# A change to a kernel

A Trainium2 kernel in raw Bass. Each change is traced through the code before it is run; then its result is given, and at the end why.

## The inputs

From the reference program:

~~~python
D_MODEL = 1024
BATCH = 1
SEQ = 256
DEPTH = 2
D_FF = 2816
GDN_HEADS = 8
GDN_DK = 128
GDN_DV = 128
CONV_K = 4
CHUNK = 64
MLA_HEADS = 8
Q_LORA = 384
KV_LORA = 256
QK_NOPE = 128
QK_ROPE = 64
V_HEAD = 128
ROPE_THETA = 10000.0
Q_BLOCK = 128
EPS = 1e-6
N_MOD = 9
GDN_QK = GDN_HEADS * GDN_DK
GDN_V = GDN_HEADS * GDN_DV
GDN_CONV_C = 2 * GDN_QK + GDN_V
MLA_QK = QK_NOPE + QK_ROPE
IN_SIZES = (GDN_CONV_C, GDN_V, GDN_HEADS, GDN_HEADS, Q_LORA, KV_LORA, QK_ROPE, D_MODEL, D_MODEL)
N_IN = GDN_CONV_C + GDN_V + 2 * GDN_HEADS + Q_LORA + KV_LORA + QK_ROPE + 2 * D_MODEL
GRID_W = 64
CTX_LEN = 256
N_MIXERS = 3
SSD_D_INNER = 2 * D_MODEL
SSD_HEAD_DIM = 64
SSD_N_HEADS = SSD_D_INNER // SSD_HEAD_DIM
SSD_N_GROUPS = 4
SSD_D_STATE = 128
SSD_CONV_W = 5
SSD_CHUNK = 128
SSD_GN = SSD_N_GROUPS * SSD_D_STATE
SSD_CONV_DIM = SSD_D_INNER + 2 * SSD_GN
SSD_IN_DIM = SSD_D_INNER + SSD_CONV_DIM + 2 * SSD_N_HEADS
POOL_WINDOWS = (2, 4, 8, 16)
POOL_GROUPS = 4
HY_ORDER = 2
def setup_inputs(seed=0):
    out = dict(first_inputs(seed))
    for name, value in second_inputs(seed + 1).items():
        if name != "x":
            out[name + "_2"] = value
    return out
def setup_inputs(seed=0):
    import zlib
    import numpy as np
    out = dict(_drawn_inputs(seed))
    spreads = {}
    factors = {'ada_b': 2.724,
     'mla_q_lat_gain': 8.0,
     'mla_kv_lat_gain': 4.514,
     'mla_q_norm': 8.0,
     'mla_k_norm': 8.0,
     'ctx_2': 3.927,
     'c_ctx_2': 3.368,
     'ssd_conv_b_2': 8.0,
     'ssd_d_2': 6.351,
     'ssd_norm_g_2': 13.66,
     'pool_b_2': 33.154,
     'pool_scale_2': 7.406}
    for name, (base, spread) in spreads.items():
        noise = np.random.default_rng([zlib.crc32(name.encode()), seed]).standard_normal(out[name].shape)
        drawn = base * np.exp(spread * noise) if base else spread * noise
        out[name] = __import__('jax').numpy.asarray(drawn.astype(out[name].dtype))
    for name, factor in factors.items():
        out[name] = (out[name] * factor).astype(out[name].dtype)
    return out
~~~

## The kernel

This version passes the check below. Parts that the changes do not touch are left out, as marked.

~~~python
import math
from contextlib import ExitStack
import numpy as np
import concourse.bass as bass
from concourse import mybir
from concourse.alu_op_type import AluOpType as ALU
ACT = mybir.ActivationFunctionType
F32, F32R, I32 = mybir.dt.float32, mybir.dt.float32r, mybir.dt.int32
AX = mybir.AxisListType
P = 128
T = 256
D = 1024
KD = D // P
FT = 2816 // P
EPS = 1e-6
N_MOD = 9
DEPTH = 2
UNIT = 8
SLOTS = 8
# ... lines 20 to 26 stand in the diff
LEVELS = 5
HALF = P // 2
PAIRS = GROUP // 2
MERGES = PAIRS * (LEVELS + 1)
GROWN = PAIRS * (LEVELS + 2)
NEG = -1.0e30
SH = 32
ROWS = 2 * SH
N_X, N_BC = 16, 4
SW_RING = 6
Z_BANKS = (4, 7)
TINY = 1.0e-30
Q_TILES, K_TILES = 8, 8
LAT_Q, LAT_KV = 3, 2
ROPE = 64
ATTN_AHEAD = 3
SCALE = 192.0 ** -0.5
CONST = {}
_at = 0
for _name, _n in (
    ("ident", P), ("ones", P), ("eps", 1), ("neg", 3 * P), ("first_t", HALF), ("eye", HALF), ("masks", LEVELS * HALF), ("rot", P),
    ("attn", 3 * P), ("inv_freq", 1), ("row", 31), ("row_0", 31), ("row_1", 31), ("half_0", 1), ("half_1", 1), ("q_scale", 1), ("lat_scale", 1), ("pick2", ROWS),
):
    CONST[_name] = (_at, _n)
    _at += _n
N_CONST = _at
N_FIRST = sum(CONST["eps"])
PAR1 = {}
_at = 0
for _name, _n in (
    ("ada_b", N_MOD * KD), ("gain", 3 * KD), ("conv", 24 * 4), ("out_gain", 1), ("lat_gain", 5),
    ("q_norm", 2), ("k_norm", 2), ("a_log", 1), ("dt_bias", 1),
):
    PAR1[_name] = (_at, _n)
    _at += _n
N_PAR1 = _at
PAR2 = {}
_at = 0
for _name, _n in (
    ("ada_b", N_MOD * KD), ("gain", 3 * KD), ("conv", 24 * 5), ("conv_b", 24), ("d_skip", 16), ("norm_g", 16),
    ("a_log", 1), ("dt_bias", 1), ("pool_b", KD), ("pool_scale", KD), ("final_g", KD),
):
    PAR2[_name] = (_at, _n)
    _at += _n
N_PAR2 = _at
WINDOWS = (2, 4, 8, 16)
GRID_W = 64
def constants():
# ... lines 75 to 134 left out
    for at, v in parts:
        c[at : at + v.shape[0], 0] = v
    return c
def first_mix_units(w_in, q_up, kv_up, branch_a, branch_b, w_out):
    at = np.cumsum([0, 3072, 1024, 8, 8, 384, 256, 64, 1024, 1024])
    part = [w_in[:, a:b] for a, b in zip(at[:-1], at[1:])]
    qkv, z, b_raw, a_raw, q_lat, kv_lat, k_pe, gate_a, gate_b = part
    pad = lambda n: np.zeros((D, n), np.float32)
    ba = np.concatenate([b_raw, pad(24), a_raw, pad(88)], 1)
    proj = np.concatenate([qkv, ba, q_lat, kv_lat, k_pe, k_pe, z], 1)
    out = [by_tile(proj)]
    q = q_up.reshape(384, HEADS, 192)
    q = np.concatenate([q[:, :, :P].reshape(384, -1), q[:, :, P:].reshape(384, -1)], 1)
    q = tiles(np.concatenate([q, np.zeros((P, q.shape[1]), np.float32)], 0))
    out.append(q.transpose(1, 0, 2, 3).reshape(6, 8, P, P).transpose(0, 2, 1, 3))
    kv = kv_up.reshape(256, HEADS, 256)
    k = tiles(kv[:, :, :P].reshape(256, -1)).transpose(1, 0, 2, 3).reshape(2, 8, P, P)
    out.append(k.transpose(0, 2, 1, 3))
    out.append(by_row(kv[:, :, P:].reshape(256, -1)))
    gate_b, branch_a, branch_b = by_tile(gate_b), by_tile(branch_a), by_tile(branch_b)
    kinds = dict(a=branch_a, b=branch_b, g=gate_b)
    gates = np.stack([kinds[kind][m] for kind, m in GATE_UNITS])
    out += [by_tile(gate_a), gates, by_tile(w_out)]
    return out
EARLY_A = 4
GATE_UNITS = [("a", _m) for _m in range(EARLY_A)] + [("g", 0), ("g", 1)]
for _m in range(KD):
    GATE_UNITS += [("a", _m)] * (_m >= EARLY_A) + [("b", _m)] + ([("g", _m + 2)] if _m + 2 < KD else [])
def y_steps(kind, m):
    done = [unit for unit in GATE_UNITS if unit[0] != "g"]
    return done.index((kind, m)) + 1
def ssd_in_units(w_in, context):
    xbc = w_in[:, 2048:5120][:, : (20 if context else 24) * P]
    dt = np.concatenate([w_in[:, 5120:5184], np.zeros((D, P - 64), np.float32)], 1)
    xs, bc = xbc[:, : N_X * P], xbc[:, N_X * P :]
    return [by_tile(np.concatenate([bc, dt, xs], 1))]
def ssd_out_units(w_in, w_out):
    out = tiles(w_out).reshape(4, 4, 4, 2, P, P).transpose(0, 2, 3, 1, 4, 5).reshape(KD * 2, UNIT, P, P)
    return [by_tile(w_in[:, :2048]), out.transpose(0, 2, 1, 3)]
def pool_units(w):
    w = w.reshape(4, 2, P, 2, P).transpose(0, 3, 1, 2, 4)
    return [w.reshape(2, UNIT, P, P).transpose(0, 2, 1, 3)]
def ada_tiles(w):
    return w.T.reshape(-1, P, D)
class Stage:
    def __init__(self, kind, block, layer, n=0, on_ctx=False, n_conv=0, vec=0, n_vec=3, ada0=0, ada_n=0,
                 gate_add=0.0, gate_scale=None, what=None, ada_units=ADA_UNITS, late_gate=False):
        self.kind, self.block, self.layer = kind, block, layer
        self.n = n
        self.on_ctx = on_ctx
        self.n_conv = n_conv
        self.vec, self.ada0, self.ada_n = vec, ada0, ada_n
        self.n_vec = n_vec
        self.gate_add, self.gate_scale = gate_add, gate_scale
        self.what = what
        self.ada_units = ada_units
# ... lines 191 to 197 stand in the diff
        if self.block == 1:
            at, n = PAR1[name]
            return p.par1[:, self.layer, at : at + n]
        at, n = PAR2[name]
        return p.par2[:, self.layer, at : at + n]
    def at(self, name):
        return self.base.get(name, 0)
UNITS = {"ffn": 2 * FT + FT, "project": 39, "up": 10, "attn": KD, "gates": 32, "mix": N_X, "ssd_out": N_X, "pool": 2}
def units_of(st):
# ... lines 207 to 212 stand in the diff
    if kind == "prep":
        n = dict(mod_prep=st.n_vec)
# ... lines 215 to 221 stand in the diff
        n = dict(proj_out=39, conv_step=2 * 24, conv_done=24, act_done=24, sq_done=16, sums_done=1,
                 inv_step=2, inv_ready=2, o_root=2, len_row=16, normed=16, conv_pad=4,
                 gdn_step=4, rows_ready=3, cols_ready=1, gate_fn=6, cols_done=1)
    if kind == "gdn":
        n = dict(gdn_step=2 * PAIRS, cols_ready=1, exp_cum=1, rows_done=8,
                 kb_ready=8, exponent_ready=16, row_exp=8, decay_ready=8, pairs_done=8, pairs_used=16, sq_done=8,
                 inv_grown=2 * GROWN, turned_done=8, turned_used=8, first_turned=2 * PAIRS, conv_pad=1,
                 first_both=4 * PAIRS, lp_done=2 * MERGES, lq_done=2 * MERGES, new_ready=2 * MERGES, wu_done=8,
                 v0_ready=8, state_done=8, state_ready=8, v1_done=8, v1_ready=8, o_done=8,
                 out_ready=8, sums_done=1, inv_step=2, o_inv=1, o_sq=8, o_root=2, len_row=8, o_gated=8, oa_ready=8)
    if kind == "up":
        n = dict(lat_sq=6, up_out=20, up_summed=20, up_sq=20, lat_sum=1, lat_ready=5, lat_var=2,
                 lat_root=1, lat_rows=2, lat_scaled=5, lat_rounded=5, rope_in=5, rope_out=5, rope_step=10, rope_turned=5,
                 rinv_rows=2, values_out=4, head_var=4, cols_done=1, cols_ready=2)
    if kind == "attn":
        n = dict(head_rinv=8, head_normed=8, masked=8, scored=8, weighed=8, weights_out=8, weights_turned=8, ob_out=8,
                 mixed=8, max_ready=8, exped=8, den_ready=8, gate_act=KD, o_rounded=4, o_split=4)
    if kind == "gates":
        n = dict(gate_act=KD, y_step=16, o_split=1, o_rounded=1, y_split=3, y_rounded=3, y_ready=8, x_ready=8)
    if kind == "ssd_in":
        k = st.n_conv
        n = dict(sturned=10 if st.on_ctx else 8, sturn_out=10 if st.on_ctx else 8, cols_done=1, cols_ready=1)
        n |= dict(xw_ready=16, state_sum=8, state_out=8) if st.on_ctx else dict(tables_rounded=1, cb_done=4, cb_out=4)
        n |= dict(proj_out=k + 1, conv_step=3 * k, conv_done=k, act_done=k, conv_pad=4,
                 gate_fn=5 if st.on_ctx else 6, dt_step=6 if st.on_ctx else 7, dt_ready=1 if st.on_ctx else 2)
    if kind == "mix":
        n = dict(tables_rounded=1, g_row=64, sx_exp=64, g_exp=64,
                 c_dec=64, sw_ready=64, sy_part=32, sy_out=16, gate_act=16, sz_made=16, sz_gated=16, sz_sq=16, sz_added=12)
    if kind == "ssd_out":
        n = dict(sz_summed=3, sz_var=4, o_root=2, len_row=4, gy_scaled=16, mix_rounded=16, mix_split=16, x_ready=8)
    if kind == "pool":
# ... lines 253 to 259 stand in the diff
            n |= dict(c_row_full=16, c_row_ready=1)
    if st.late_gate:
        n |= dict(mod_prep=2)
    return n
def plan_of(stages):
    base, unit, tile = {}, 0, 0
    for st in stages:
        st.base = dict(base)
        st.unit0 = unit
        tile += st.ada_n
        unit += units_of(st)
        for name, k in signals(st).items():
            base[name] = base.get(name, 0) + k
    return unit, tile, base
class Program:
    def __init__(self, nc, ctx, stages, dram):
        self.nc, self.stages, self.dram = nc, stages, dram
        self.n_units, self.n_ada, self.total = plan_of(stages)
        self.ctx = ctx
        sb = lambda name, shape, dt=F32: ctx.enter_context(nc.sbuf_tensor(name, shape, dt))
        self.w_lo = self.over("w_lo", 0, [P, SLOTS, UNIT, P], F32R)
        self.raw = sb("raw", [P, SLOTS, UNIT * P])
        self.w_hi = sb("w_hi", [P, SLOTS, UNIT, P], F32R)
        self.ada_w = sb("ada_w", [P, ADA_SLOTS, D])
        self.ada_raw = sb("ada_raw", [P, self.n_ada])
        self.x = sb("x", [P, KD, T])
        self.h_hi = sb("h_hi", [P, KD, T], F32R)
        self.h_lo = sb("h_lo", [P, KD, T], F32R)
        self.tmp = sb("tmp", [P, KD, T])
        self.sq_sum = self.tmp[:, 4]
        self.sq_part = self.tmp[:, 5:7]
        self.c_row = self.tmp[:, 0:4].rearrange("p m n -> p (m n)")
        self.rinv = sb("rinv", [P, T])
        self.var = sb("var", [P, T])
        self.mean = sb("mean", [P, 2])
        self.root = sb("root", [P, 2])
        self.table = sb("table", [P, 1])
        self.const = sb("const", [P, N_CONST])
        self.ident_r = self.over("ident_r", 0, [P, P], F32R)
        self.par1 = sb("par1", [P, DEPTH, N_PAR1])
        self.par2 = sb("par2", [P, DEPTH, N_PAR2])
        self.pick_r = sb("pick_r", [P, ROWS], F32R)
        self.len_parts = self.over("len_parts", 0, [P, T], F32R)
        self.scols = sb("scols", [P, 2, 2, 64])
        self.mod = sb("mod", [P, N_MOD, KD])
        self.mod_a = sb("mod_a", [P, 3, KD])
        self.mod_g = sb("mod_g", [P, 3, KD])
        self.row_parts = self.over("row_parts", 0, [P, T], F32R)
# ... lines 308 to 322 left out
        self.qkv = self.over("qkv", 0, [P, 24, T])
# ... lines 324 to 366 left out
        self.c_exp = self.tmp[:, 0:4]
        self.sz_sums = self.tmp[:, 4:8]
# ... lines 369 to 381 left out
        self.positions = self.tmp[:, 4].bitcast(I32)
        self.angle = self.tmp[:, 5]
        self.inv_h = self.tmp[:, 0:GROUP].rearrange("p i (b c n) -> p i b c n", b=2, c=2)
        self.inv_t = self.tmp[:, GROUP : 2 * GROUP]
# ... lines 386 to 390 left out
        self.psum = ctx.enter_context(nc.psum_tensor("psum", [P, 8, 512], F32))
        self.sem = {}
# ... lines 393 to 407 left out
        at, n = CONST[name]
        return self.const[:, at : at + n]
    def pick(self, name, t):
        at = CONST[name][0]
# ... lines 412 to 422 left out
def groups(eng, n, per, body):
    whole = n // per
    for c in range(per):
        body(0, c)
    if whole > 1:
        with eng.Fori(1, whole) as g:
            for c in range(per):
                body(g, c)
    for c in range(n - whole * per):
        body(whole, c)
# ... lines 433 to 453 left out
def load_units(p, sp, late):
# ... lines 455 to 463 left out
    for to, src in late:
# ... lines 465 to 476 left out
def first_pair(p, pe, st, outs):
# ... lines 478 to 480 left out
    for b, out in enumerate(halves):
        pe.wait_ge(p.sem["lo_ready"], u0 + b + 1)
        for k in range(UNIT):
            if b == 0:
                pe.wait_ge(p.sem["h_rounded"], a("h_rounded") - KD + k + 1)
# ... lines 486 to 489 left out
    for b, out in enumerate(halves):
        for k in range(UNIT):
            if b == 0:
                pe.wait_ge(p.sem["h_ready"], a("h_ready") - KD + k + 1)
# ... lines 494 to 520 left out
            split_hi(p, act, HEAD_SPLITS.index(s))
def head_vector(p, dve, st, first):
    dve.wait_ge(p.sem["head_row_ready"], 1)
    for s in range(st.ada_n):
        ada_dot(p, dve, s, p.head_row[:])
        if s == 5:
            dve.wait_ge(p.sem["loaded"], p.n_loads)
            last_square(p, dve, first)
        if s == 12:
            root_vector(p, dve, first)
        if s in HEAD_SPLITS:
            split_lo(p, dve, HEAD_SPLITS.index(s))
def ada_by(st, unit):
    return st.ada0 + min(unit, st.ada_units) * st.ada_n // st.ada_units
def prep_vector(p, dve, st):
    v, n, prep = p.nc.vector, st.n, st.at("mod_prep")
    k = st.n_vec * KD
    dve.wait_ge(p.sem["ada_summed"], st.ada0 + 3 * n * KD + k)
    raw = p.ada_raw[:, st.ada0 + 3 * n * KD : st.ada0 + 3 * n * KD + k]
    mod = p.mod[:, 3 * n : 3 * n + st.n_vec]
    v.tensor_tensor(
        mod.rearrange("p v m -> p (v m)"), raw, st.par(p, "ada_b")[:, 3 * n * KD : 3 * n * KD + k], ALU.add
    ).then_inc(p.sem["mod_prep"], 1)
    dve.wait_ge(p.sem["mod_prep"], prep + 1)
    v.scalar_tensor_tensor(
        p.mod_a[:, n], mod[:, 1], 1.0, st.par(p, "gain")[:, n * KD : n * KD + KD], ALU.add, ALU.mult
    ).then_inc(p.sem["mod_prep"], 1)
    if st.n_vec == 3:
        v.tensor_scalar(p.mod_g[:, n], mod[:, 2], st.gate_add, st.gate_scale[n], ALU.add, ALU.mult).then_inc(
            p.sem["mod_prep"], 1)
    dve.wait_ge(p.sem["mod_prep"], prep + st.n_vec)
def late_gate(p, dve, st):
    v, n, done = p.nc.vector, st.n, st.at("mod_prep")
    at = (3 * n + 2) * KD
    dve.wait_ge(p.sem["ada_summed"], at + KD)
    v.tensor_tensor(
        p.mod[:, 3 * n + 2], p.ada_raw[:, at : at + KD], st.par(p, "ada_b")[:, at : at + KD], ALU.add
    ).then_inc(p.sem["mod_prep"], 1)
    dve.wait_ge(p.sem["mod_prep"], done + 1)
    v.tensor_scalar(p.mod_g[:, n], p.mod[:, 3 * n + 2], st.gate_add, st.gate_scale[n], ALU.add, ALU.mult).then_inc(
        p.sem["mod_prep"], 1)
    dve.wait_ge(p.sem["mod_prep"], done + 2)
def norm_gpsimd(p, pool, st):
    a, x, mult = st.at, st.x(p), ALU.mult
    if st.unit0 and not st.gathered:
        pool.wait_ge(p.sem["ada_summed"], a("ada_summed"))
    if a("h_ready"):
        pool.wait_ge(p.sem["h_ready"], a("h_ready"))
# ... lines 569 to 575 stand in the diff
        p.nc.gpsimd.tensor_tensor(to, x[:, m], x[:, m], mult).then_inc(p.sem["sq_ready"], 1)
        step += 1
        if st.gathered and m:
            pool.wait_ge(p.sem["sq_ready"], step)
            p.nc.gpsimd.tensor_tensor(p.sq_sum, p.sq_sum, to, ALU.add).then_inc(p.sem["sq_ready"], 1)
            step += 1
def last_square(p, dve, st):
    a, x, m = st.at, st.x(p), KD - 1
    if st.on_ctx:
        dve.wait_ge(p.sem["fetched"], 16)
    if st.unit0:
        dve.wait_ge(p.sem["ada_summed"], a("ada_summed"))
    if a("h_ready"):
        dve.wait_ge(p.sem["h_ready"], a("h_ready"))
    if a("x_ready"):
        dve.wait_ge(p.sem["x_ready"], a("x_ready"))
    p.nc.vector.tensor_tensor(p.tmp[:, m], x[:, m], x[:, m], ALU.mult).then_inc(p.sem["last_sq"], 1)
def norm_tensor(p, pe, st):
    a, mm, ones = st.at, p.nc.tensor.matmul, p.c("ones")[:, 0:1]
# ... lines 595 to 604 stand in the diff
            ins = mm(p.psum[:, 2, c : c + 1], sq[:, c * P : c * P + P], ones, start=m == 0 and c == 0,
                     stop=m == len(squares), skip_group_check=True)
    ins.then_inc(p.sem["sum_done"], 1)
    pe.wait_ge(p.sem["norm_step"], a("norm_step") + 1)
    for c in range(2):
        ins = mm(p.psum[:, 3, c * P : c * P + P], p.root[:, c : c + 1].to_broadcast([P, P]), p.c("ident"),
# ... lines 611 to 622 stand in the diff
    if st.unit0:
        split_hi(p, act, st.unit0 + AHEAD)
        root_scalar(p, act, st)
    if st.whole:
        return
    for m in range(KD):
        act.wait_ge(p.sem["scaled"], a("scaled") + m + 1)
        p.nc.scalar.activation(
            p.h_hi[:, m], p.tmp[:, m], ACT.Identity, bias=p.mod[:, 3 * st.n, m : m + 1]
        ).then_inc(p.sem["h_rounded"], 1)
    for s in range(AHEAD + 1 if st.unit0 else len(HEAD_SPLITS), AHEAD + 2):
        split_hi(p, act, st.unit0 + s)
def lead(p, dve, st):
    nxt = st.norm
    if nxt.kind == "norm":
        prep_vector(p, dve, nxt.prep)
        split_lo(p, dve, nxt.unit0 + AHEAD)
    nxt.led = True
def norm_vector(p, dve, st):
    nc, a, x = p.nc, st.at, st.x(p)
    if not st.unit0:
        prep_vector(p, dve, st.prep)
    else:
        last_square(p, dve, st)
        if st.prepped:
            split_lo(p, dve, st.behind.unit0 + AHEAD + 1)
        if not st.led:
            split_lo(p, dve, st.unit0 + AHEAD)
        if not st.led and not st.prepped:
            prep_vector(p, dve, st.prep)
        root_vector(p, dve, st)
    dve.wait_ge(p.sem["rinv_ready"], a("rinv_ready") + 1)
    for m in range(KD):
        nc.vector.scalar_tensor_tensor(
            p.tmp[:, m], x[:, m], p.mod_a[:, st.n, m : m + 1], p.psum[:, 3, 0:T], ALU.mult, ALU.mult
        ).then_inc(p.sem["scaled"], 1)
    if st.whole:
        return
    for m in range(KD):
        norm_lo(p, dve, st, m)
    for s in range(AHEAD + 1 if st.unit0 else len(HEAD_SPLITS), AHEAD + 2):
        split_lo(p, dve, st.unit0 + s)
def norm_lo(p, dve, st, m):
    dve.wait_ge(p.sem["h_rounded"], st.at("h_rounded") + m + 1)
    p.nc.vector.scalar_tensor_tensor(
        p.h_lo[:, m], p.tmp[:, m], p.mod[:, 3 * st.n, m : m + 1], p.h_hi[:, m].bitcast(F32), ALU.add, ALU.subtract
    ).then_inc(p.sem["h_ready"], 1)
def ffn_tensor(p, pe, st):
# ... lines 671 to 689 left out
    for m in range(KD):
        if m >= 4:
            pe.wait_ge(p.sem["x_ready"], a("x_ready") + m - 3)
# ... lines 693 to 703 left out
def ffn_scalar(p, act, st):
    a, u0, nc = st.at, st.unit0, p.nc
    if st.ada_n:
        act.wait_ge(p.sem["h_ready"], a("h_ready"))
# ... lines 708 to 727 left out
def ffn_vector(p, dve, st):
# ... lines 729 to 754 left out
    for j in range(FT):
# ... lines 756 to 758 left out
        for m, end in enumerate(ends):
            if j == min(end + 1, FT - 1):
# ... lines 761 to 766 left out
                ).then_inc(p.sem["x_ready"], 1)
# ... lines 768 to 770 left out
def project_tensor(p, pe, st):
# ... lines 772 to 783 left out
    for t in range(8, 39):
# ... lines 785 to 790 left out
        for h in lengths_at(t):
# ... lines 792 to 794 left out
        if t == FIRST_ROWS:
            pe.wait_ge(p.sem["normed"], a("normed") + 16)
# ... lines 797 to 803 left out
LENGTH_BANKS = (2, 3, 6)
def lengths_at(t):
    h = 3 * (t - FIRST_LENGTH)
    return range(max(h, 0), max(min(h + 3, 16), 0))
# ... lines 808 to 817 left out
def length_row(p, pe, st, t):
    if t == 0:
        pe.wait_ge(p.sem["inv_ready"], st.at("inv_ready") + 2)
    if t >= 3:
        pe.wait_ge(p.sem["normed"], st.at("normed") + t - 2)
    p.nc.tensor.matmul(
        p.psum[:, LENGTH_BANKS[t % 3], 0:T], p.pick_r[:, t : t + 1].to_broadcast([P, P]), p.len_parts[:],
        start=True, stop=True).then_inc(p.sem["len_row"], 1)
def project_scalar(p, act, st):
    a, u0, nc = st.at, st.unit0, p.nc
    w = st.par(p, "conv").rearrange("p (t j) -> p t j", j=4)
    if st.layer == 0:
        act.wait_ge(p.sem["h_ready"], a("h_ready"))
# ... lines 831 to 834 left out
    def head(g, c):
# ... lines 836 to 842 left out
        nc.scalar.activation(p.qkv[:, t], raw, ACT.Copy, scale=w[:, t, 3:4])
# ... lines 844 to 847 left out
    def silu(g, c):
# ... lines 849 to 851 left out
        nc.scalar.activation(p.qkv[:, t], p.qkv[:, t], ACT.Silu).then_inc(p.sem["act_done"], 1)
# ... lines 853 to 875 left out
    soft, fn = p.soft[32 : 32 + HEADS], a("gate_fn")
    act.wait_ge(p.sem["proj_out"], a("proj_out") + 25)
    f(p.rows[0:HEADS], ba[0:HEADS], ACT.Tanh, scale=0.5).then_inc(p.sem["gate_fn"], 1)
    f(p.exp_a[32 : 32 + HEADS], st.par(p, "a_log")[32 : 32 + HEADS], ACT.Exp).then_inc(p.sem["gate_fn"], 1)
    f(soft, ba[32 : 32 + HEADS], ACT.Abs, bias=dt_bias).then_inc(p.sem["gate_fn"], 1)
    act.wait_ge(p.sem["gate_fn"], fn + 3)
    f(soft, soft, ACT.Exp, scale=-1.0).then_inc(p.sem["gate_fn"], 1)
    act.wait_ge(p.sem["gate_fn"], fn + 4)
    f(soft, soft, ACT.Ln, bias=1.0).then_inc(p.sem["gate_fn"], 1)
def project_gpsimd(p, pool, st):
    a, nc = st.at, p.nc
    def one(g, c):
        t = g * 4 + c
        pool.wait_ge(p.sem["act_done"], t + (a("act_done") + 1))
        nc.gpsimd.tensor_tensor(p.inv[:, t], p.qkv[:, t], p.qkv[:, t], ALU.mult).then_inc(p.sem["sq_done"], 1)
    if st.unit0:
        pool.wait_ge(p.sem["unit_done"], st.unit0)
    for s in range(4):
        nc.gpsimd.memset(p.conv_in[:, s, 0:3], 0.0).then_inc(p.sem["conv_pad"], 1)
    if st.layer == 0:
        pool.wait_ge(p.sem["unit_done"], st.unit0 + 1)
        trig_gpsimd(p, pool)
    groups(pool, 16, 4, one)
def project_vector(p, dve, st):
    a, u0, nc = st.at, st.unit0, p.nc
    w = st.par(p, "conv").rearrange("p (t j) -> p t j", j=4)
    dve.wait_ge(p.sem["conv_pad"], a("conv_pad") + 4)
    def conv(g, c):
        t = g * 8 + c
        if c > 1 or not isinstance(g, int) or g:
            split_lo(p, dve, u0 + AHEAD + c, g)
        dve.wait_ge(p.sem["proj_out"], g * 8 + (a("proj_out") + c + 1))
        out, src = p.qkv[:, t], p.conv_in[:, c % 4]
        for j in range(3):
            if j:
                dve.wait_ge(p.sem["conv_step"], g * 16 + (a("conv_step") + 2 * c + j))
            nc.vector.scalar_tensor_tensor(
                out, src[:, j : j + T], w[:, t, j : j + 1], out, ALU.mult, ALU.add
            ).then_inc(p.sem["conv_step" if j < 2 else "conv_done"], 1)
    for t in range(24):
        conv(t // 8, t % 8)
        if t == 21:
            rows, step = p.rinv[0:16], a("inv_step")
            dve.wait_ge(p.sem["sums_done"], a("sums_done") + 1)
            nc.vector.tensor_scalar(rows, p.psum[0:16, 7, 0:T], 1.0, EPS, ALU.mult, ALU.add).then_inc(
                p.sem["inv_step"], 1)
            dve.wait_ge(p.sem["inv_step"], step + 1)
            nc.vector.reciprocal(rows, rows).then_inc(p.sem["inv_step"], 1)
# ... lines 924 to 929 stand in the diff
            nc.vector.tensor_tensor(
                p.len_parts[ROWS : ROWS + 16], p.rinv[0:16], p.len_parts[0:16].bitcast(F32), ALU.subtract
            ).then_inc(p.sem["inv_ready"], 1)
        if t == 29:
            gate_vector(p, dve, st)
        if t == 34:
            dve.wait_ge(p.sem["gate_fn"], a("gate_fn") + 6)
# ... lines 937 to 948 stand in the diff
                p.sem["cols_ready"], 1)
        if t > FIRST_ROWS:
            if t == FIRST_ROWS + 1:
                dve.wait_ge(p.sem["cols_ready"], a("cols_ready") + 1)
            decays(p, dve, st.gdn, 2 * (t - FIRST_ROWS - 1), 2 * (t - FIRST_ROWS))
def gate_vector(p, dve, st):
    a, v, step = st.at, p.nc.vector, st.at("gdn_step")
    def link(ins):
        nonlocal step
        step += 1
        ins.then_inc(p.sem["gdn_step"], 1)
        dve.wait_ge(p.sem["gdn_step"], step)
    beta, raw_g, cum = p.rows[0:HEADS], p.rows2[32 : 32 + HEADS], p.rows[32 : 32 + HEADS]
    dve.wait_ge(p.sem["gate_fn"], a("gate_fn") + 1)
    link(v.tensor_scalar(beta, beta, 0.5, 0.5, ALU.mult, ALU.add))
    dve.wait_ge(p.sem["gate_fn"], a("gate_fn") + 5)
    link(v.tensor_scalar(raw_g, p.lat[32 : 32 + HEADS, 6], st.par(p, "dt_bias")[32 : 32 + HEADS], 0.0, ALU.add, ALU.max))
    link(v.tensor_tensor(raw_g, raw_g, p.soft[32 : 32 + HEADS], ALU.add))
    link(v.tensor_scalar(raw_g, raw_g, p.exp_a[32 : 32 + HEADS], -1.0, ALU.mult, ALU.mult))
    for c in range(2):
        part = slice(c * P, c * P + P)
        v.tensor_tensor_scan(
            cum[:, part], p.c("ones")[32 : 32 + HEADS], raw_g[:, part], 0.0, ALU.mult, ALU.add
        ).then_inc(p.sem["rows_ready"], 1)
ROW_BANKS = ((2, 3, 6, 7), (0, 1, 2, 3))
PAIR_BANKS = ((0, 1, 4, 5), (4, 5, 6, 7))
def decays(p, dve, gdn, first, last):
    a, v = gdn.at, p.nc.vector
    for h in range(first, last):
        i, bank = h % GROUP, ROW_BANKS[h // GROUP][h % GROUP]
        dve.wait_ge(p.sem["rows_done"], a("rows_done") + h + 1)
        v.tensor_tensor(p.kb[:, i], p.qkv[:, 8 + h], p.psum[:, bank, T : 2 * T], ALU.mult).then_inc(
            p.sem["kb_ready"], 1)
        for c in range(2):
            v.scalar_tensor_tensor(
                p.decay[:, i, c * P : c * P + P], p.psum[:, bank, c * P : c * P + P],
                p.cols[:, c, 1, h : h + 1], p.c("neg")[:, 0:P], ALU.subtract, ALU.add,
            ).then_inc(p.sem["exponent_ready"], 1)
def gdn_vector(p, dve, st):
    a, v = st.at, p.nc.vector
    step = a("gdn_step")
    masks = p.c("masks").rearrange("p (l n) -> p l n", n=HALF)
    def scores(gq):
        nonlocal step
        for i in range(GROUP):
            h = gq * GROUP + i
            if gq:
# ... lines 996 to 1018 left out
    def levels(gq):
        at = lambda name, per: a(name) + gq * per
        with dve.Fori(0, LEVELS) as level:
# ... lines 1022 to 1029 left out
            for b in range(PAIRS):
                dve.wait_ge(p.sem["lq_done"], level * PAIRS + (at("lq_done", MERGES) + b + 1))
                grown = p.tmp[:, 2 * b : 2 * b + 2].rearrange("p i n -> p (i n)")
# ... lines 1033 to 1064 left out
def o_gate(p, dve, gdn, h):
    dve.wait_ge(p.sem["o_sq"], gdn.at("o_sq") + h + 1)
    p.nc.vector.tensor_tensor(p.qkv[:, h], p.qkv[:, h], p.z[:, h], ALU.mult).then_inc(p.sem["o_gated"], 1)
# ... lines 1068 to 1073 left out
def o_scale(p, dve, gdn, h):
    dve.wait_ge(p.sem["o_gated"], gdn.at("o_gated") + h + 1)
    dve.wait_ge(p.sem["len_row"], gdn.at("len_row") + h + 1)
    p.nc.vector.scalar_tensor_tensor(
        p.qkv[:, h], p.qkv[:, h], gdn.par(p, "out_gain"), p.psum[:, 4 + h % 2, 0:T], ALU.mult, ALU.mult
# ... lines 1079 to 1096 left out
def gdn_gpsimd(p, pool, st):
# ... lines 1098 to 1101 left out
    for h in range(HEADS):
        pool.wait_ge(p.sem["row_exp"], a("row_exp") + h + 1)
        pool.wait_ge(p.sem["pairs_done"], a("pairs_done") + h + 1)
        v.tensor_tensor(p.qkv[:, h, P:T], p.qkv[:, h, P:T], p.exp_row[:, h % GROUP], ALU.mult).then_inc(p.sem["sq_done"], 1)
# ... lines 1106 to 1109 left out
def gdn_scalar(p, act, st):
# ... lines 1111 to 1150 left out
    def outs(gq):
        for i in range(GROUP):
            h = gq * GROUP + i
            act.wait_ge(p.sem["o_done"], a("o_done") + h + 1)
            f(p.qkv[:, h], p.psum[:, 4 + i, 0:T], ACT.Copy).then_inc(p.sem["out_ready"], 1)
    def squares(gq):
        for i in range(GROUP):
            h = gq * GROUP + i
            act.wait_ge(p.sem["out_ready"], a("out_ready") + h + 1)
            f(p.o_square(h), p.qkv[:, h], ACT.Square).then_inc(p.sem["o_sq"], 1)
# ... lines 1161 to 1184 left out
    squares(0)
    latents(0, LAT_Q)
    outs(1)
    squares(1)
# ... lines 1189 to 1197 left out
def gdn_tensor(p, pe, st):
# ... lines 1199 to 1201 left out
    def pair_tiles(gq):
        for i in range(GROUP):
# ... lines 1204 to 1207 left out
            for c in range(2):
                part = slice(c * P, c * P + P)
                k = p.qkv[:, 8 + h, part]
                mm(p.psum[:, bank, part], k, p.kb[:, i, part], start=True, stop=True)
                ins = mm(p.psum[:, bank, T + c * P : T + c * P + P], k, p.qkv[:, h, part], start=True, stop=True)
            ins.then_inc(p.sem["pairs_done"], 1)
            pe.wait_ge(p.sem["row_exp"], a("row_exp") + h + 1)
            for n, src in enumerate((8 + h, 8 + h, 16 + h, 16 + h)):
                part = slice(n % 2 * P, n % 2 * P + P)
                ins = nc.tensor.transpose(p.psum[:, ROW_BANKS[gq][i], n * P : n * P + P], p.qkv[:, src, part], ident)
            ins.then_inc(p.sem["turned_done"], 1)
    def inverse(gq):
        at = lambda name, per: a(name) + gq * per
# ... lines 1221 to 1290 left out
    def outs(gq):
        for i in range(GROUP):
# ... lines 1293 to 1296 left out
            mm(p.psum[:, 4 + i, P:T], p.w_s[:, i, P:T], p.qkv[:, h, P:T], start=True, stop=False)
# ... lines 1298 to 1323 left out
def o_length(p, pe, gdn, h):
# ... lines 1325 to 1330 left out
    ).then_inc(p.sem["len_row"], 1)
TWO_PI = (6.28125, 0.0019350051879882812, 3.0199159819567e-07)
ROUND = 12582912.0
def trig_gpsimd(p, pool):
    v, step, shifted = p.nc.gpsimd, 0, p.tmp[:, 6]
# ... lines 1336 to 1360 left out
def up_gpsimd(p, pool, st):
    a, nc = st.at, p.nc
    for j in range(N_UP):
# ... lines 1364 to 1367 left out
        nc.gpsimd.tensor_tensor(p.tmp[:, j % 8], src, src, ALU.mult).then_inc(p.sem["up_sq"], 1)
def up_tensor(p, pe, st):
# ... lines 1370 to 1383 left out
    def total(j):
        pe.wait_ge(p.sem["up_sq"], a("up_sq") + j + 1)
        sq = p.tmp[:, j % 8]
        if j < 8:
            ins = mm(rows, p.pick("row", j), sq, start=j == 0, stop=False, skip_group_check=True)
        elif j < 12:
# ... lines 1390 to 1450 left out
def up_scalar(p, act, st):
    a, u0, nc, f = st.at, st.unit0, p.nc, p.nc.scalar.activation
    for j in range(N_UP):
# ... lines 1454 to 1461 left out
        elif j % 4 == 0:
# ... lines 1463 to 1533 left out
def gate_a_scalar(p, act, attn, m):
    act.wait_ge(p.sem["unit_done"], attn.unit0 + m + 1)
    p.nc.scalar.activation(p.tmp[:, m], p.psum[:, GATE_A_BANKS[m], 0:T], ACT.Tanh, scale=0.5).then_inc(p.sem["gate_act"], 1)
# ... lines 1537 to 1545 left out
def early_y(p, dve, gates, m):
    dve.wait_ge(p.sem["unit_done"], gates.unit0 + m + 1)
    p.nc.vector.scalar_tensor_tensor(
        p.y[:, m], p.tmp[:, m], 1.0, p.psum[:, OUT_BANKS[m], 0:T], ALU.add, ALU.mult
# ... lines 1550 to 1552 left out
    q0, q1, both = slice(0, P), slice(P, T), slice(0, T)
# ... lines 1554 to 1605 left out
def attn_vector(p, dve, st):
# ... lines 1607 to 1618 left out
    for i in range(HEADS + 1):
# ... lines 1620 to 1644 left out
        if i < 4:
            pair = slice(2 * i, 2 * i + 2)
            dve.wait_ge(p.sem["o_rounded"], a("o_rounded") + i + 1)
            v.tensor_tensor(p.oa_lo[:, pair], p.qkv[:, pair], p.oa_hi[:, pair].bitcast(F32), ALU.subtract).then_inc(
# ... lines 1649 to 1653 left out
def attn_scalar(p, act, st):
# ... lines 1655 to 1658 left out
    for i in range(HEADS + ATTN_AHEAD + 1):
# ... lines 1660 to 1670 left out
        if i < 4:
# ... lines 1672 to 1674 left out
            f(p.oa_hi[:, pair], p.qkv[:, pair], ACT.Copy).then_inc(p.sem["o_rounded"], 1)
# ... lines 1676 to 1689 left out
def gates_tensor(p, pe, st):
    a, u0 = st.at, st.unit0
    freed = []
    for n, (kind, m) in enumerate(GATE_UNITS):
# ... lines 1694 to 1696 left out
        sem, count = freed[n - 4]
# ... lines 1698 to 1701 left out
        hi, lo = dict(g=(p.h_hi, p.h_lo), a=(p.oa_hi, p.oa_lo), b=(p.ob_hi, p.ob_lo))[kind]
# ... lines 1703 to 1706 left out
    for m in range(KD):
        s = u0 + len(GATE_UNITS) + m
        pe.wait_ge(p.sem["lo_ready"], s + 1)
        if m >= 4:
            pe.wait_ge(p.sem["x_ready"], a("x_ready") + m - 3)
# ... lines 1712 to 1726 left out
    for n, (kind, m) in enumerate(GATE_UNITS):
# ... lines 1728 to 1741 left out
def gates_vector(p, dve, st):
# ... lines 1743 to 1751 left out
    for n, (kind, m) in enumerate(GATE_UNITS):
        if n >= 3:
            split_lo(p, dve, u0 + AHEAD + n)
        if kind == "a" and n >= EARLY_A:
            dve.wait_ge(p.sem["unit_done"], u0 + n + 1)
            v.scalar_tensor_tensor(
                p.y[:, m], p.tmp[:, m], 1.0, p.psum[:, OUT_BANKS[n % 4], 0:T], ALU.add, ALU.mult
# ... lines 1759 to 1772 left out
    for m in range(KD):
# ... lines 1774 to 1779 left out
        ).then_inc(p.sem["x_ready"], 1)
SSD_BANKS = (5, 4, 7, 6)
def turned_at(st, u):
    if st.on_ctx and u in (8, 9):
# ... lines 1784 to 1792 left out
def ssd_in_tensor(p, pe, st):
    a, u0, mm, ident, n_bc = st.at, st.unit0, p.nc.tensor.matmul, p.c("ident"), st.n_dt
    last = 7 + 2 * st.on_ctx
    def turn(j):
        s0, s1 = turned_pair(st, j)
        pe.wait_ge(p.sem["act_done"], a("act_done") + (s1 - N_X + 1 if s1 >= N_X else s1 + n_bc + 1))
# ... lines 1799 to 1810 left out
    def b_by_c(g):
        pe.wait_ge(p.sem["act_done"], a("act_done") + N_BC + g + 1)
# ... lines 1813 to 1843 left out
        if not st.on_ctx and u in (17, 19, 21, 23):
            b_by_c((u - 17) // 2)
        if st.on_ctx and u in (16, 20):
# ... lines 1847 to 1859 left out
def ssd_in_scalar(p, act, st):
# ... lines 1861 to 1864 left out
    def silu(k):
# ... lines 1866 to 1868 left out
        f(tile, tile, ACT.Silu).then_inc(p.sem["act_done"], 1)
# ... lines 1870 to 1909 left out
        if not st.on_ctx and u in (18, 20, 22, 24):
# ... lines 1911 to 2069 left out
        bank = 5 + q // 2 % 2
# ... lines 2071 to 2156 left out
def mix_vector(p, dve, st):
# ... lines 2158 to 2173 left out
    for q in range(SH):
# ... lines 2175 to 2181 left out
        elif q >= 4:
# ... lines 2183 to 2194 left out
def ssd_out_tensor(p, pe, st):
    a, u0, mm = st.at, st.unit0, p.nc.tensor.matmul
    def row(g):
# ... lines 2198 to 2200 left out
        mm(p.psum[:, g, 0:T], p.c("ident")[0:16, g : g + 1].to_broadcast([16, P]), rows[0:16],
           start=True, stop=True).then_inc(p.sem["len_row"], 1)
# ... lines 2203 to 2241 left out
def ssd_out_vector(p, dve, st):
# ... lines 2243 to 2247 left out
    for g in range(4):
        dve.wait_ge(p.sem["len_row"], a("len_row") + g + 1)
# ... lines 2250 to 2271 left out
def out_x(p, dve, st, x, m):
# ... lines 2273 to 2278 left out
    ).then_inc(p.sem["x_ready"], 1)
def pool_tensor(p, pe, st):
    a, u0, mm = st.at, st.unit0, p.nc.tensor.matmul
    def turn(i):
        pe.wait_ge(p.sem["h_ready"], a("h_ready") - KD + (2 * i + 2 if i < 3 else KD))
# ... lines 2284 to 2296 left out
    def mixed(g):
# ... lines 2298 to 2303 left out
        for b in range(2):
            t = 2 * g + b
            if t >= 4:
                pe.wait_ge(p.sem["x_ready"], a("x_ready") + t - 3)
# ... lines 2308 to 2327 left out
def pool_scalar(p, act, st):
    a, f, norm = st.at, p.nc.scalar.activation, st.before
    def whole(m):
        act.wait_ge(p.sem["scaled"], norm.at("scaled") + m + 1)
        f(p.h_f32[:, m], p.tmp[:, m], ACT.Identity, bias=p.mod[:, 3 * norm.n, m : m + 1]).then_inc(p.sem["h_ready"], 1)
# ... lines 2333 to 2342 left out
    def scaled(g):
        for t in (2 * g, 2 * g + 1):
# ... lines 2345 to 2348 left out
            if t >= 2:
                act.wait_ge(p.sem["x_ready"], a("x_ready") + t - 1)
            f(p.sz[:, t % 2], p.psum[:, t % 4, 0:T], ACT.Identity,
              scale=p.mod_g[:, 1, t : t + 1], bias=p.mod_a[:, 1, t : t + 1]).then_inc(p.sem["pool_step"], 1)
    for m in range(4):
        whole(m)
    tokens(0)
    for m in range(4, 6):
        whole(m)
    tokens(1)
    for m in range(6, 8):
        whole(m)
# ... lines 2361 to 2365 left out
    scaled(0)
    high(2)
    scaled(1)
    high(3)
    split_hi(p, act, norm.unit0 + AHEAD + 1)
    scaled(2)
    scaled(3)
def pool_vector(p, dve, st):
# ... lines 2374 to 2380 left out
    def out(g):
        for t in (2 * g, 2 * g + 1):
            dve.wait_ge(p.sem["pool_step"], a("pool_step") + t + 1)
            v.tensor_tensor(x[:, t], x[:, t], p.sz[:, t % 2], ALU.add).then_inc(p.sem["x_ready"], 1)
    v.tensor_tensor(p.mod_g[:, 1], p.mod_g[:, 1], st.par(p, "pool_scale"), ALU.mult).then_inc(p.sem["pool_factor"], 1)
    prep_vector(p, dve, st.norm.prep)
    st.norm.prepped = True
# ... lines 2388 to 2397 left out
def final_vector(p, dve, st):
    last_square(p, dve, st)
    root_vector(p, dve, st)
    dve.wait_ge(p.sem["rinv_ready"], st.at("rinv_ready") + 1)
    for m in range(KD):
        p.nc.vector.scalar_tensor_tensor(
            p.tmp[:, m], p.x[:, m], st.par(p, "final_g")[:, m : m + 1], p.psum[:, 3, 0:T], ALU.mult, ALU.mult
        ).then_inc(p.sem["y_normed"], 1)
def fetch_scalar(p, act, st):
    if st.at("x_ready"):
        act.wait_ge(p.sem["x_ready"], st.at("x_ready"))
# ... lines 2409 to 2412 left out
STAGES = {
    "tensor": dict(norm=norm_tensor, ffn=ffn_tensor, project=project_tensor, gdn=gdn_tensor,
                   up=up_tensor, attn=attn_tensor, gates=gates_tensor, ssd_in=ssd_in_tensor,
                   mix=mix_tensor, ssd_out=ssd_out_tensor, pool=pool_tensor, final=norm_tensor),
    "scalar": dict(norm=norm_scalar, ffn=ffn_scalar, project=project_scalar, gdn=gdn_scalar, up=up_scalar,
                   attn=attn_scalar, gates=gates_scalar, ssd_in=ssd_in_scalar, mix=mix_scalar,
                   ssd_out=ssd_out_scalar, pool=pool_scalar, final=root_scalar, fetch=fetch_scalar),
    "vector": dict(norm=norm_vector, ffn=ffn_vector, project=project_vector, gdn=gdn_vector,
                   up=up_vector, attn=attn_vector, gates=gates_vector, ssd_in=ssd_in_vector,
                   mix=mix_vector, ssd_out=ssd_out_vector, pool=pool_vector, final=final_vector),
    "gpsimd": dict(norm=norm_gpsimd, final=norm_gpsimd,
# ... lines 2424 to 2426 left out
ADA_HEAD = 16
def plan():
    stages = []
    tile = 0
    def add(kind, **more):
        stages.append(Stage(kind, **more))
    def branch(n, vec, tiles, which, n_vec=3, fetch=None, **more):
        nonlocal tile
        late = not which and not n
        add("prep", n=n, n_vec=2 if late else n_vec, ada0=ADA_FIRST[which], **more)
        add("norm", n=n, **more)
        stages[-1].prep = stages[-2]
        if fetch:
            add("fetch", what=fetch, **more)
        if n != 1:
            add("ffn", n=n, vec=vec, ada0=tile, ada_n=tiles, late_gate=late, ada_units=64 if late else ADA_UNITS, **more)
            tile += tiles
    more = dict(block=1, layer=0, gate_add=1.0, gate_scale=(0.5, 0.5, 0.5))
    add("head", ada_n=ADA_HEAD, **more)
    tile += ADA_HEAD
    for layer in range(DEPTH):
        more["layer"] = layer
        branch(0, 0, (72 - ADA_HEAD, 28)[layer], layer, **more)
        branch(1, 0, 0, layer, **more)
        for kind in ("project", "gdn", "up", "attn", "gates"):
            add(kind, n=1, **more)
        branch(2, (0, 2)[layer], (44, 40)[layer], layer, fetch="ctx" if layer == DEPTH - 1 else None, **more)
    more = dict(block=2, layer=0, gate_add=0.0, gate_scale=(0.5, 1.0, 0.5))
    branch(0, 1, 40, 2, on_ctx=True, **more)
    branch(1, 1, 0, 2, n_vec=2, on_ctx=True, **more)
    add("ssd_in", n=1, n_conv=20, on_ctx=True, **more)
    branch(0, 1, 40, 3, **more)
    branch(1, 1, 0, 3, **more)
    add("ssd_in", n=1, n_conv=24, **more)
    add("mix", n=1, **more)
    add("ssd_out", n=1, **more)
    branch(2, 1, 40, 3, fetch="means", **more)
    more["layer"] = 1
    branch(0, 1, 24, 4, **more)
    branch(1, 1, 0, 4, **more)
    add("pool", n=1, **more)
    branch(2, 1, 0, 4, **more)
    add("final", **more)
    for at, st in enumerate(stages):
        if st.kind == "pool":
            st.before = next(prev for prev in reversed(stages[:at]) if prev.kind == "norm")
            st.before.whole = True
# ... lines 2474 to 2479 stand in the diff
            stages[at - 1].gdn = stages[at + 1].gdn = st
        if st.kind == "up":
            st.attn = stages[at + 1]
            st.attn.gates = stages[at + 2]
        if st.kind == "ssd_in":
            st.n_dt = N_BC if st.on_ctx else 2 * N_BC
            if st.on_ctx:
                st.next_norm = stages[at + 2]
                st.next_norm.gathered = st.next_norm.squared = True
            else:
                st.mix = stages[at + 1]
                st.mix.out = stages[at + 2]
    return stages
def build(nc, dram, out, stages):
    with ExitStack() as ctx:
        p = Program(nc, ctx, stages, dram)
        loads = [(p.par1[:], dram["par1"]), (p.x[:], dram["x"])]
        late = [(p.const[:, N_FIRST:], dram["const"][:, N_FIRST:]), (p.par2[:], dram["par2"])]
        n_loads = p.n_loads = 16 * len(loads)
        block = ctx.enter_context(nc.Block())
        first = next(st for st in stages if st.kind == "norm")
        def walk(eng, which):
            for st in stages:
                if st.kind == "project":
                    eng.wait_ge(p.sem["tables_loaded"], 48)
                if st.kind in STAGES[which] and not (which == "gpsimd" and st.squared):
                    STAGES[which][st.kind](p, eng, st)
        @block.sync
        def _(sp):
            sp.dma_start(p.head_row[:], dram["c"][0]).then_inc(p.sem["head_row_full"], 16)
            sp.dma_start(p.const[:, :N_FIRST], dram["const"][:, :N_FIRST]).then_inc(p.sem["tables_loaded"], 16)
            for to, src in loads:
                sp.dma_start(to, src).then_inc(p.sem["loaded"], 16)
            load_units(p, sp, late)
            for m in range(0, KD, 2):
                sp.wait_ge(p.sem["y_normed"], m + 2)
                sp.dma_start(out[:, m : m + 2], p.tmp[:, m : m + 2]).then_inc(p.sem["stored"], 16)
            sp.wait_ge(p.sem["stored"], 16 * KD // 2)
        @block.gpsimd
        def _(pool):
            nc.gpsimd.memset(p.rows[:], 0.0).then_inc(p.sem["rows_cleared"], 1)
            pool.wait_ge(p.sem["loaded"], n_loads)
            walk(pool, "gpsimd")
        @block.scalar
        def _(act):
            for s in range(ADA_SLOTS):
                ada_load(p, act, s)
# ... lines 2527 to 2540 left out
def gather_inputs(i):
# ... lines 2542 to 2575 left out
    return dict(stream=stream, ada=ada, par1=par1, par2=par2, c=c, x=tokens(f("x")[0]), ctx=tokens(g("ctx")[0]), means=window_means(), const=constants(),
# ... lines 2577 to 2591 left out
~~~

## The check

Each version is built for the chip and then run in the instruction-level simulator with its race detector on. The run must end, and the outputs must be finite and agree with the reference within bounds. A version can fail by a data race, a semaphore race, a deadlock, NaN or inf, wrong values, a read of memory that it has not written, or a refusal by the build. The simulator fills memory that was never written with NaN and refuses most reads of bytes that still belong to an earlier tile.

## Change 1, to the kernel above

~~~diff
--- before.py
+++ after.py
@@ -20,7 +20,7 @@
 AHEAD = 4
 ADA_SLOTS = 4
 ADA_UNITS = 60
-SQ_STEPS = 2 * (KD - 1) - 1
+LATE_SQUARES = 3
 HEAD_SPLITS = (9, 11, 13)
 HEADS = 8
 GROUP = 4
@@ -191,7 +191,7 @@
         self.late_gate = late_gate
         self.norm = None
         self.led = False
-        self.gathered = self.squared = self.whole = self.prepped = False
+        self.gathered = self.squared = self.whole = self.prepped = self.late = False
     def x(self, p):
         return p.ctx_x if self.on_ctx else p.x
     def par(self, p, name):
@@ -207,6 +207,11 @@
     if st.kind == "ssd_in":
         return st.n_conv + 1
     return UNITS.get(st.kind, 0)
+def late_squares(st):
+    return LATE_SQUARES if st.late else 0
+def sq_steps(st):
+    n = KD - 1 - late_squares(st)
+    return 2 * n - 1 if st.gathered else n
 def signals(st):
     kind = st.kind
     n = {}
@@ -215,7 +220,7 @@
     if kind == "head":
         n = dict(head_row_full=16, head_row_ready=1)
     if kind == "norm":
-        n = dict(sq_ready=SQ_STEPS if st.gathered else KD - 1, last_sq=1, sum_done=1, norm_step=1, root_ready=1, rinv_ready=1, scaled=KD, h_rounded=0 if st.whole else KD, h_ready=KD)
+        n = dict(sq_ready=sq_steps(st), last_sq=1, sum_done=1, norm_step=1, root_ready=1 + late_squares(st), rinv_ready=1, scaled=KD, h_rounded=0 if st.whole else KD, h_ready=KD)
     if kind == "ffn":
         n = dict(gate_act=FT, mid_step=2 * FT, mid_ready=FT, x_ready=KD)
     if kind == "project":
@@ -253,7 +258,7 @@
         n = dict(sturned=4, sturn_out=4, pooled=8, mix_rounded=8, mix_split=8, pool_out=6,
                  pool_factor=2, pool_step=8, x_ready=8)
     if kind == "final":
-        n = dict(sq_ready=SQ_STEPS if st.gathered else KD - 1, last_sq=1, sum_done=1, norm_step=1, root_ready=1, rinv_ready=1, y_normed=8)
+        n = dict(sq_ready=sq_steps(st), last_sq=1, sum_done=1, norm_step=1, root_ready=1, rinv_ready=1, y_normed=8)
     if st.ada_n:
         n |= dict(ada_summed=st.ada_n)
         if kind != "head":
@@ -569,7 +574,7 @@
     if st.on_ctx:
         pool.wait_ge(p.sem["fetched"], 16)
     step = a("sq_ready")
-    for m in range(KD - 1):
+    for m in range(KD - 1 - late_squares(st)):
         if a("x_ready"):
             pool.wait_ge(p.sem["x_ready"], a("x_ready") - KD + m + 1)
         to = (p.sq_sum if m == 0 else p.sq_part[:, m % 2]) if st.gathered else p.tmp[:, m]
@@ -595,10 +600,15 @@
     squares = [p.tmp[:, m] for m in range(KD - 1)]
     if st.gathered:
         squares = [p.sq_sum]
-        pe.wait_ge(p.sem["sq_ready"], a("sq_ready") + SQ_STEPS)
+        pe.wait_ge(p.sem["sq_ready"], a("sq_ready") + sq_steps(st))
+        squares += [p.tmp[:, n] for n in range(late_squares(st))]
+        if st.late:
+            pe.wait_ge(p.sem["root_ready"], a("root_ready") + 1)
     for m, sq in enumerate(squares + [p.tmp[:, KD - 1]]):
         if m == len(squares):
             pe.wait_ge(p.sem["last_sq"], a("last_sq") + 1)
+        elif st.late and m:
+            pe.wait_ge(p.sem["root_ready"], a("root_ready") + m)
         elif not st.gathered:
             pe.wait_ge(p.sem["sq_ready"], a("sq_ready") + m + 1)
         for c in range(2):
@@ -611,12 +621,17 @@
                  start=True, stop=True)
     ins.then_inc(p.sem["rinv_ready"], 1)
 def root_scalar(p, act, st):
+    a, x = st.at, st.x(p)
+    for n in range(late_squares(st)):
+        m = KD - 1 - late_squares(st) + n
+        act.wait_ge(p.sem["x_ready"], a("x_ready") - KD + m + 1)
+        p.nc.scalar.activation(p.tmp[:, n], x[:, m], ACT.Square).then_inc(p.sem["root_ready"], 1)
     p.nc.scalar.activation(p.table[:], p.c("eps"), ACT.Sqrt)
     act.wait_ge(p.sem["sum_done"], st.at("sum_done") + 1)
     p.nc.scalar.activation(p.mean[:], p.psum[:, 2, 0:2], ACT.Sqrt, bias=p.c("eps"), scale=1.0 / D).then_inc(
         p.sem["root_ready"], 1)
 def root_vector(p, dve, st):
-    dve.wait_ge(p.sem["root_ready"], st.at("root_ready") + 1)
+    dve.wait_ge(p.sem["root_ready"], st.at("root_ready") + late_squares(st) + 1)
     p.nc.vector.reciprocal(p.root[:], p.mean[:]).then_inc(p.sem["norm_step"], 1)
 def norm_scalar(p, act, st):
     a = st.at
@@ -924,6 +939,12 @@
             dve.wait_ge(p.sem["inv_step"], step + 2)
             nc.vector.tensor_scalar(rows, rows, p.c("q_scale")[0:16], None, ALU.mult).then_inc(p.sem["inv_ready"], 1)
     for t in range(24, 39):
+        for h in lengths_at(t - 1):
+            dve.wait_ge(p.sem["act_done"], a("act_done") + h + 1)
+            dve.wait_ge(p.sem["len_row"], a("len_row") + h + 1)
+            nc.vector.tensor_tensor(
+                p.qkv[:, h], p.qkv[:, h], p.psum[:, LENGTH_BANKS[h % 3], 0:T], ALU.mult
+            ).then_inc(p.sem["normed"], 1)
         split_lo(p, dve, u0 + AHEAD + t)
         if t == 25:
             dve.wait_ge(p.sem["o_root"], a("o_root") + 2)
@@ -937,12 +958,6 @@
             nc.vector.tensor_tensor(
                 p.gdn_parts[ROWS : 2 * ROWS], p.rows[0:ROWS], p.gdn_parts[0:ROWS].bitcast(F32), ALU.subtract
             ).then_inc(p.sem["rows_ready"], 1)
-        for h in lengths_at(t - 1):
-            dve.wait_ge(p.sem["act_done"], a("act_done") + h + 1)
-            dve.wait_ge(p.sem["len_row"], a("len_row") + h + 1)
-            nc.vector.tensor_tensor(
-                p.qkv[:, h], p.qkv[:, h], p.psum[:, LENGTH_BANKS[h % 3], 0:T], ALU.mult
-            ).then_inc(p.sem["normed"], 1)
         if t == GATE_COLS + 2:
             dve.wait_ge(p.sem["cols_done"], a("cols_done") + 1)
             nc.vector.tensor_copy(p.cols[:].rearrange("p c b h -> p (c b h)"), p.psum[:, 7, 0 : 4 * HEADS]).then_inc(
@@ -2474,6 +2489,7 @@
         if st.kind in ("ffn", "gates", "ssd_out", "pool"):
             st.norm = next(nxt for nxt in stages[at + 1 :] if nxt.kind != "prep")
             st.norm.gathered = True
+            st.norm.late = st.kind in ("ssd_out", "pool")
             if st.kind == "pool":
                 st.norm.behind = st.before
         if st.kind == "gdn":
~~~

### Trace

1. Hunks in order.
 - `SQ_STEPS` becomes `LATE_SQUARES = 3`, and `Stage` gains `late`.
 - `late_squares` and `sq_steps` are new, and `signals` uses them for `sq_ready` and `root_ready`.
 - `norm_gpsimd` stops three tiles early.
 - `norm_tensor` reads `tmp[:, 0..2]` and waits on `root_ready`; PSUM bank 2 holds the sums.
 - `root_scalar` writes squares of `x[:, 4..6]` to `tmp[:, 0..2]`. `root_vector` waits for a larger count.
 - `project_vector` moves the length loop (`qkv`, `LENGTH_BANKS` 2, 3, 6, `normed`) ahead of `split_lo` and the `t == 25` block.
 - `plan` sets `late` for norms after `ssd_out` and `pool`.

2. Who is late? Each of `ssd_out` and `pool` is followed by `prep` and `norm` with n=2, not on ctx, not `whole`, so `late` and `gathered` hold together. The last ffn's `norm` is the `final` stage, with `late` False, so `root_ready=1` there is right. `plan()` sets the flags before `Program` calls `plan_of`. For the other norms `sq_steps` gives 2*7-1 = 13 gathered, or 7, as before.

3. Counts on GpSimd in a late norm: range(4). m=0 gives one increment, m=1, 2, 3 two each: 7. `sq_steps` is 2*4-1 = 7. The buffers stay `tmp[:, 4]` and `tmp[:, 5:7]`. This closes.

4. Counts on `root_ready`: ScalarE gives base+1, +2, +3 for the squares and +4 for the Sqrt into `p.mean`. `root_vector` waits for base+3+1, so `mean` is written. Could another engine supply these counts? Only `root_scalar` is printed incrementing the name, on one engine whose queue the Trainium skill states to be strict FIFO, so each count names one instruction. `signals` gives 1+3.

5. PE loop by hand: `squares` = [tmp4, tmp0, tmp1, tmp2], plus tmp7, length 5. m=0 follows `sq_ready` base+7 and `root_ready` base+1. At m=1 the wait is base+1, at m=2 base+2, at m=3 base+3. m=4 equals `len(squares)` and takes `last_sq` and `stop`. Tiles covered: 0..3 in tmp4, 4, 5, 6 in tmp0..2, 7 in tmp7. Every square is summed once, and only m=0, c=0 has `start`, as before.

6. Which x does ScalarE read? m = 7-3+n = 4, 5, 6, with wait `a("x_ready") - 8 + m + 1`, i.e. base-3, -2, -1. DVE signals tiles in order, so x[4], x[5], x[6] are final. `st.at` and `st.x` are defined for every stage that calls `root_scalar`, and both operands are SBUF fp32, legal for an activation.

7. Are tmp0..2 free when ScalarE writes them?
 - `c_row` covers tmp0..3, but only a stage with `ada_n` gets `c_row_full`, and neither `ssd_out` nor `pool` has it. The late norm's own ffn comes after the norm.
 - For pool, `whole(m)` on ScalarE is the printed reader of tmp; the `x_ready` wait before each late square follows DVE's wait for `pool_step`, which ScalarE raises after `whole(m)`.
 - For ssd_out, `c_exp` belongs to mix, and a final x tile needs mix's results. Unprinted aliases of tmp cannot be checked.
 - Afterwards DVE writes `tmp[:, m]` behind `rinv_ready`, which follows `norm_step`, which follows `sum_done`; that is after every PE read of the squares.

8. PSUM bank 2 now starts earlier: formerly 13 steps implied x tile 6, now only x tile 4 is implied. Does someone still read bank 2? In pool, ScalarE reads `p.psum[:, t % 4, 0:T]`, bank 2 for t=2 and 6. The first late square stands behind `scaled(3)` on the ScalarE queue, and PE's wait for `root_ready` base+1 is therefore behind the t=6 read. That is what the wait before the loop buys; without it `sq_ready` alone would not cover t=6. Bank 3 is touched only after `last_sq` and the Sqrt.

9. In ssd_out the reader of the output banks is DVE, in `out_x`, and its bank lines are left out. If tile 6 sat in bank 2, base+1 (x tile 4) would not order that read. `ssd_out_units` orders weights as (k group, pair of output tiles, tile of pair, k within group): reshape (4, 4, 4, 2), transposed 0, 2, 3, 1. So all eight outputs accumulate across the four k groups, while `row(g)` puts lengths into `p.psum[:, g, 0:T]`, banks 0..3. Eight tiles of 256 fp32 are 8 KiB per partition, four 2 KiB banks, which points to banks 4..7. The length rows themselves are read by DVE to make the inputs of the output matmuls, so they are done before any x tile. An inference rather than a printed line; it favours no conflict.

10. Circular wait in the norm? ScalarE does `split_hi(unit0 + 4)`, then the squares, then waits `sum_done`. PE now needs those squares, so it needs that `split_hi`. With 8 slots the unit replaces unit0-4, which PE has passed by then. DVE's `last_square` and `split_lo` calls precede `root_vector`, so its side of those slots does not wait for the sum. No cycle shows.

11. The project move. DVE at t now waits `len_row` for `lengths_at(t - 1)` before `split_lo(u0 + AHEAD + t)`. PE issues those rows in its trip t-1, needing `lo_ready` for unit t-1; DVE has already split through unit t-1+4. `length_row` h>=3 waits `normed` h-2: for a trip's rows 3, 4, 5 it needs 1, 2, 3, made by DVE when it handles rows 0, 1, 2. All of these are earlier in DVE's own order or interleaved in the same loop, exactly as before.

12. Row 0 also waits `inv_ready` base+2, and the second increment is in the `t == 25` block, now after the length loop. At t=25 the loop covers `lengths_at(24)`, non-empty only if `FIRST_LENGTH` <= 24. That would be a deadlock. `FIRST_LENGTH` is left out. At 25 or more, DVE passes t=25 with an empty range and makes `inv_ready` before t=26. Sixteen rows at three a trip take six trips, so starting at 25 or 26 finishes on PE by 31, and `FIRST_ROWS` lies after the `t == 34` rows work, so there is slack and no reason for PE to start a row in the trip before its input is produced.

13. `gate_vector` at 29 and the rows at 34 touch `rows`, `rows2`, `gdn_parts`, not `qkv` 0..15 or banks 2, 3, 6. The `normed` order is unchanged, and `len_row` still precedes each read of the bank.

14. Weighing: no certain fault shows. The riskiest new access is PE's earlier start in bank 2, closed for pool by `pe.wait_ge(p.sem["root_ready"], a("root_ready") + 1)` and for ssd_out only by the inferred output banks. The second risk is a deadlock over an unseen `FIRST_LENGTH`. The forecast is a pass.

Verdict before the run: it passes the check (chance of passing: 82 in 100).

### Result

The version passed the check.

## Why change 1 passed

A near version failed with a data race:

~~~text
PsumBankConflict: PSUM bank conflict (core 0): Activation READ(psum) and the earlier PE WRITE(psum) both use PSUM bank 2, partitions 0-31, and nothing orders them: the earlier instruction is PE instruction #21106 and engine Activation is only synchronized with PE instructions through #21098.
Prior Instruction I-32227 :  PE Matmult out=[dt.float32@psum_set+1025:[[4096, 128], [1, 1]]] in=[dt.float32@const_set+128:[[1763, 128], [1, 1]], dt.float32@tmp_set+1152:[[2048, 128], [1, 128]]] start_tensor_calc=False stop_tensor_calc=False tile_size=(128, 128) tile_position=(0, 0) 
[cut]
~~~

From that version to this one:

~~~diff
--- before.py
+++ after.py
@@ -603,4 +603,6 @@
         pe.wait_ge(p.sem["sq_ready"], a("sq_ready") + sq_steps(st))
         squares += [p.tmp[:, n] for n in range(late_squares(st))]
+        if st.late:
+            pe.wait_ge(p.sem["root_ready"], a("root_ready") + 1)
     for m, sq in enumerate(squares + [p.tmp[:, KD - 1]]):
         if m == len(squares):
~~~

The place most easily broken is PSUM bank 2 in a late norm. `norm_gpsimd` now stops after tile 3, so `sq_ready` at `sq_steps(st)`, 2*4-1 = 7, only implies that x tile 3 is final. Before, 13 steps implied tile 6. With that wait alone PE can start `mm(p.psum[:, 2, c : c + 1], ...)` while ScalarE in pool still has to run `f(p.sz[:, t % 2], p.psum[:, t % 4, 0:T], ...)` for t = 6, which is bank 2.

The line that prevents this is `pe.wait_ge(p.sem["root_ready"], a("root_ready") + 1)`. The first late square is issued behind `scaled(3)` on ScalarE, whose queue the Trainium skill gives as strict FIFO, so its increment puts every pool read of bank 2 before the first matmul.

The near version lacks just these two lines. Its message names a PE matmul into column 1 of bank 2 (`psum_set+1025`), reading `tmp_set+1152`, which is the second half of `tmp[:, 4]`, that is `p.sq_sum`, followed by an unordered Activation read of bank 2. The Activation instruction is cut off, so the pool read at t = 6 is likely. The rule is in the message; the skill also forbids two engines in one bank and quadrant at once.

On a chip. No chip run of this version is shown, and a pass in the simulator leaves that open.

The trace in hindsight. The forecast was right. Step 8 decided it and named the right bank, tile and line.

Step 8's "now only x tile 4 is implied" counts the new wait: seven `sq_ready` steps alone imply x tile 3, and tile 4 comes from the wait itself; in pool that wait implies tile 5 too, since `scaled(3)`, earlier on ScalarE, waits for `x_ready` base+6 at t = 7. Step 9 reads `row(g)` into banks 0..3 correctly; its "points to banks 4..7" is an inference, as the step itself says, because the output banks are not printed.

Steps 7 and 9 to 12 rested on left-out lines: aliases of tmp, `out_x`, the split helpers, `FIRST_LENGTH`. For the simulated run, the pass settles these doubts: no race in ssd_out's banks or in tmp0..2, and no deadlock over `inv_ready`.

To carry over. When part of a producer's work moves to another engine, check what else the old, larger semaphore count ordered: here the count had also kept PE out of a PSUM bank that ScalarE was still reading.
